# A change to a kernel

A Trainium2 kernel in Tile. Each change is traced through the code before it is run; then its result is given, and at the end why.

## The inputs

From the reference program:

~~~python
D_MODEL = 1024
BATCH = 1
SEQ = 1024
DEPTH = 1
DEC_BATCH = 1
DEC_SEQ = 1024
PAST_LEN = 128
HEAD_DIM = 64
N_HEADS = 8
N_KV = 2
GROUP = N_HEADS // N_KV
ATT_WIDTH = N_HEADS * HEAD_DIM
KV_WIDTH = N_KV * HEAD_DIM
GM_HEADS = 8
GM_HD = 64
GM_WIDTH = GM_HEADS * GM_HD
MIX_WIDTH = ATT_WIDTH + GM_WIDTH
IN_WIDTH = ATT_WIDTH + 2 * KV_WIDTH + 2 * GM_WIDTH
BLK = 128
WINDOW = 128
CHUNK = 128
N_BUCKETS = 32
MAX_DIST = 128
D_FF = int(math.ceil(8 * D_MODEL / 3 / 256) * 256)
EPS = 1e-6
NEG = -1e30
kernel_name = "hymba_style_window_gqa_gmlp_encoder"
_drawn_inputs = setup_inputs
def setup_inputs(seed: int = 0) -> dict:
    key = jax.random.key(seed)
    ks = jax.random.split(key, 20)
    f = jnp.float32
    nrm = lambda k, shape, s: jax.random.normal(k, shape, f) * s
    L = DEPTH
    return {
        "x_prompt": nrm(ks[0], (BATCH, SEQ, D_MODEL), 1.0),
        "x_sample": nrm(ks[1], (DEC_BATCH, DEC_SEQ, D_MODEL), 1.0),
        "rel_bias_table": nrm(ks[2], (N_BUCKETS, N_HEADS), 0.5),
        "norm1": 1.0 + nrm(ks[3], (L, D_MODEL), 0.05),
        "w_in": nrm(ks[4], (L, D_MODEL, IN_WIDTH), D_MODEL ** -0.5),
        "q_gain": 1.0 + nrm(ks[5], (L, HEAD_DIM), 0.05),
        "k_gain": 1.0 + nrm(ks[6], (L, HEAD_DIM), 0.05),
        "sink": nrm(ks[7], (L, N_HEADS), 0.5),
        "v_gain": 1.0 + nrm(ks[8], (L, GM_WIDTH), 0.05),
        "w_s": nrm(ks[9], (L, GM_HEADS, CHUNK, CHUNK), CHUNK ** -0.5),
        "b_s": 1.0 + nrm(ks[10], (L, GM_HEADS, CHUNK), 0.1),
        "attn_out_gain": 1.0 + nrm(ks[11], (L, ATT_WIDTH), 0.05),
        "gmlp_out_gain": 1.0 + nrm(ks[12], (L, GM_WIDTH), 0.05),
        "w_o": nrm(ks[13], (L, MIX_WIDTH, D_MODEL), MIX_WIDTH ** -0.5),
        "norm2": 1.0 + nrm(ks[14], (L, D_MODEL), 0.05),
        "w_gate": nrm(ks[15], (L, D_MODEL, D_FF), D_MODEL ** -0.5),
        "w_up": nrm(ks[16], (L, D_MODEL, D_FF), D_MODEL ** -0.5),
        "w_down": nrm(ks[17], (L, D_FF, D_MODEL), D_FF ** -0.5),
    }
def setup_inputs(seed=0):
    import zlib
    import numpy as np
    out = dict(_drawn_inputs(seed))
    spreads = {}
    factors = {'sink': 64.0, 'v_gain': 3.129, 'b_s': 3.565}
    for name, (base, spread) in spreads.items():
        noise = np.random.default_rng([zlib.crc32(name.encode()), seed]).standard_normal(out[name].shape)
        drawn = base * np.exp(spread * noise) if base else spread * noise
        out[name] = __import__('jax').numpy.asarray(drawn.astype(out[name].dtype))
    for name, factor in factors.items():
        out[name] = (out[name] * factor).astype(out[name].dtype)
    return out
~~~

## The kernel

This version passes the check below.

~~~python
import math
from contextlib import ExitStack
import concourse.bass as bass
import concourse.tile as tile
from concourse import mybir
from concourse.masks import make_identity
from concourse._compat import with_exitstack
F32 = mybir.dt.float32
F32R = mybir.dt.float32r
F16 = mybir.dt.float16
AF = mybir.ActivationFunctionType
ALU = mybir.AluOpType
AX = mybir.AxisListType
P = 128
D = 1024
KD = D // P
NT = 16
TS = 8
NH = 8
NKV = 2
HD = 64
AW = 512
GW = 512
NF = 22
EPS = 1e-6
NEG = -1e30
SQRT_2_PI = math.sqrt(2.0 / math.pi)
GROUP = 4
FG = 2
@with_exitstack
def kernel_body(
    ctx: ExitStack,
    tc: tile.TileContext,
    xn: bass.AP,
    xT: bass.AP,
    w_in: bass.AP,
    w_o: bass.AP,
    wg: bass.AP,
    wu: bass.AP,
    wd: bass.AP,
    wsT: bass.AP,
    bsT: bass.AP,
    g1: bass.AP,
    go: bass.AP,
    n2: bass.AP,
    qg2: bass.AP,
    kg2: bass.AP,
    sink: bass.AP,
    vg: bass.AP,
    tab: bass.AP,
    onehot: bass.AP,
    out: bass.AP,
):
    nc = tc.nc
    cp = ctx.enter_context(tc.tile_pool(name="cp", bufs=1))
    sm = ctx.enter_context(tc.tile_pool(name="sm", bufs=4))
    big = ctx.enter_context(tc.tile_pool(name="big", bufs=4))
    k4p = ctx.enter_context(tc.tile_pool(name="k4p", bufs=1))
    psm = ctx.enter_context(tc.tile_pool(name="psm", bufs=4, space=bass.MemoryType.PSUM))
    psx = ctx.enter_context(tc.tile_pool(name="psx", bufs=4, space=bass.MemoryType.PSUM))
    dr = ctx.enter_context(tc.tile_pool(name="dr", bufs=1, space=bass.MemoryType.DRAM))
    slots = {"L": 10, "M": 8, "XL": 3, "XN": 3, "S": 11}
    def k4(tag, name, shape=(P, D), dt=F32):
        return k4p.tile(list(shape), dt, tag=tag, name=name, bufs=slots[tag])
    def h16(name, shape=(P, KD, 512), dt=F32R):
        return big.tile(list(shape), dt, tag="h16", name=name)
    def small(name, w, bufs=2, dt=F32):
        return sm.tile([P, w], dt, tag=f"s_{name}", name=name, bufs=bufs)
    def mm(name, shape):
        return psm.tile(list(shape), F32, tag="mm", name=name)
    def xx(name, shape):
        return psx.tile(list(shape), F32, tag="xx", name=name)
    def split(hi, lo, src):
        nc.scalar.copy(hi, src)
        nc.vector.tensor_sub(lo, src, hi.bitcast(F32))
    def split_gain(hi, lo, src, gain):
        nc.scalar.mul(hi, src, gain)
        nc.vector.scalar_tensor_tensor(lo, src, gain, hi.bitcast(F32), ALU.mult, ALU.subtract)
    load = nc.sync.dma_start
    store = nc.sync.dma_start
    ident = cp.tile([P, P], F32, name="ident")
    make_identity(nc, ident)
    nhalf = cp.tile([P, 16], F32, name="nhalf")
    nc.gpsimd.memset(nhalf, -0.5)
    phalf = cp.tile([P, 2], F32, name="phalf")
    nc.gpsimd.memset(phalf, 0.5)
    ones = k4("S", "ones", (P, P))
    nc.gpsimd.memset(ones, 1.0)
    def const(name, shape, src):
        t = cp.tile(list(shape), F32, name=name)
        nc.scalar.dma_start(t, src)
        return t
    g1s = const("g1s", [P, KD], g1)
    qgs = const("qgs", [P, 1], qg2)
    kgs = const("kgs", [P, 1], kg2)
    sks = const("sks", [P, NH], sink.to_broadcast([P, NH]))
    gos = const("gos", [P, KD], go)
    bss = const("bss", [P, NH], bsT)
    qg8 = cp.tile([P, 1], F32, name="qg8")
    nc.vector.tensor_scalar_mul(qg8, qgs, 1.0 / math.sqrt(HD))
    def rsqrt_mean(name, ms, w, eps):
        t = small(name + "_e", w)
        nc.vector.tensor_scalar_add(t, ms, eps)
        r = small(name + "_r", w)
        nc.gpsimd.tensor_tensor(r, t, nhalf[:, :w], ALU.pow)
        return r
    mix_a = [dr.tile([P, AW], F32, name=f"mix_a{t}") for t in range(NT)]
    mix_g = [dr.tile([P, GW], F32, name=f"mix_g{t}") for t in range(NT)]
    x1_d = [dr.tile([P, D], F32, name=f"x1_d{t}") for t in range(NT)]
    t_d = [[dr.tile([P, 4, 512], F32, name=f"t_d{s}_{i}") for i in range(7)] for s in range(2)]
    act_d = [dr.tile([P, NF // 2, 2, 512], F32, name=f"act_d{i}") for i in range(7)]
    wt_d = [dr.tile([P, NF // 2, 512], F32, name=f"wt_d{i}") for i in range(2)]
    SKEW = 640
    row_d = dr.tile([NH, P * SKEW + P], F32, name="row_d")
    rstd1 = [cp.tile([P, 1], F32, name=f"rstd1_{t}") for t in range(NT)]
    w_in_v = w_in.rearrange("(k p) c -> p k c", p=P)
    wq_hi = h16("wq_hi")
    wq_lo = h16("wq_lo")
    wkv = h16("wkv", (P, 2, KD, 256))
    hT = {}
    def split_x(t):
        st = k4("XL", f"xs{t}", (P, KD, P))
        load(st, xT[t])
        hi = k4("S", f"xh{t}", (P, KD, P), F32R)
        lo = k4("S", f"xl{t}", (P, KD, P), F32R)
        split(hi, lo, st)
        hT[t] = lambda k, hi=hi, lo=lo: (hi[:, k, :], lo[:, k, :])
    def calc_rstd1(t):
        xt = k4("XN", f"xn{t}")
        load(xt, xn[t])
        ms = small("x_ms", 1)
        nc.scalar.activation(xt, xt, AF.Square, scale=1.0 / 32.0, accum_out=ms)
        e = small("x_e", 1)
        nc.vector.tensor_scalar_add(e, ms, EPS)
        nc.gpsimd.tensor_tensor(rstd1[t], e, nhalf[:, :1], ALU.pow)
    def mm3(ps, x, w_hi, w_lo, first, last):
        xh, xl = x
        nc.tensor.matmul(ps, xh, w_hi, start=first, stop=False)
        nc.tensor.matmul(ps, xh, w_lo, start=False, stop=False)
        nc.tensor.matmul(ps, xl, w_hi, start=False, stop=last)
    def load_wq(k):
        st = k4("XN", f"wq{k}", (P, AW))
        load(st, w_in_v[:, k, 0:AW])
        split_gain(wq_hi[:, k, :], wq_lo[:, k, :], st, g1s[:, k : k + 1])
    def load_wkv(k0):
        st = k4("XN", f"wkv{k0}", (P, 4, 256))
        load(st, w_in_v[:, k0 : k0 + 4, AW : AW + 256])
        for j in range(4):
            k = k0 + j
            split_gain(wkv[:, 0, k, :], wkv[:, 1, k, :], st[:, j, :], g1s[:, k : k + 1])
    pq0 = [mm(f"pq{t}", [P, AW]) for t in range(GROUP)]
    his, los = [], []
    for k in range(KD):
        load_wq(k)
        if k % 2 == 0:
            st = k4("XL", f"xs_s{k}", (P, 2, GROUP, P))
            lo = k4("L", f"xl_s{k}", (P, 2, GROUP, P), F32R)
            hi = k4("M", f"xh_s{k}", (P, 2, GROUP, P), F32R)
            his.append(hi)
            los.append(lo)
        j = k % 2
        load(st[:, j], xT[0:GROUP, :, k, :].rearrange("t p j -> p t j"))
        split(hi[:, j], lo[:, j], st[:, j])
        for t in range(GROUP):
            mm3(pq0[t], (hi[:, j, t, :], lo[:, j, t, :]), wq_hi[:, k, :], wq_lo[:, k, :], k == 0, k == KD - 1)
    for t in range(GROUP):
        hT[t] = lambda k, t=t: (his[k // 2][:, k % 2, t, :], los[k // 2][:, k % 2, t, :])
    for k0 in (0, 4):
        load_wkv(k0)
    tabs = cp.tile([NKV * 16 + 1, NH], F32, name="tabs")
    nc.gpsimd.memset(tabs, NEG)
    nc.scalar.dma_start(tabs[0:32, :], tab)
    oh = k4("S", "oh", (33, 512))
    nc.scalar.dma_start(oh, onehot)
    ps_row = xx("ps_row", [NH, 512])
    nc.tensor.matmul(ps_row, tabs, oh, start=True, stop=True)
    rows = k4("S", "rows", (NH, 512))
    nc.vector.tensor_copy(rows, ps_row)
    store(
        bass.AP(
            tensor=row_d.tensor,
            offset=row_d.offset,
            ap=[[P * SKEW + P, NH], [SKEW + 1, P], [1, 512]],
        ),
        rows[:, None, :].to_broadcast([NH, P, 512]),
    )
    bias = h16("bias", (P, NH, 384), F32)
    load(
        bias,
        bass.AP(
            tensor=row_d.tensor,
            offset=row_d.offset + 127,
            ap=[[SKEW, P], [P * SKEW + P, NH], [1, 384]],
        ),
    )
    junk = k4("S", "junk", (P, KD, P))
    vss = cp.tile([P, 2], F32, name="vss")
    nc.gpsimd.memset(vss, 0.0)
    nc.scalar.activation(junk, wkv[:, 0, :, P:256].bitcast(F32), AF.Square, accum_out=vss[:, 0:1])
    ps_v = xx("ps_v", [P, 2])
    nc.tensor.matmul(ps_v, ones, vss, start=True, stop=True)
    vtot = cp.tile([P, 1], F32, name="vtot")
    nc.vector.tensor_scalar_add(vtot, ps_v[:, 0:1], 1e-37)
    sv = cp.tile([P, 1], F32, name="sv")
    isv = cp.tile([P, 1], F32, name="isv")
    nc.gpsimd.tensor_tensor(sv, vtot, nhalf[:, :1], ALU.pow)
    nc.gpsimd.tensor_tensor(isv, vtot, phalf[:, :1], ALU.pow)
    nc.vector.tensor_scalar_mul(sv, sv, 512.0)
    nc.vector.tensor_scalar_mul(isv, isv, 1.0 / 512.0)
    kT = {}
    vS = {}
    def seq_tiles(s):
        kT[s] = [[k4("L", f"k{c}{s}_{v}", (P, TS * P), F32R) for v in range(NKV)] for c in "hl"]
        vS[s] = k4("L", f"v{s}", (P, TS, 2, P), F16)
    qT = {}
    live = {}
    def proj_pieces(t):
        s, i = divmod(t, TS)
        if t < GROUP:
            pq = pq0[t]
        else:
            pq = mm(f"pq{t}", [P, AW])
            for k in range(KD):
                mm3(pq, hT[t](k), wq_hi[:, k, :], wq_lo[:, k, :], k == 0, k == KD - 1)
                yield
        r1 = rstd1[t]
        qk = k4("S", f"qk{t}")
        live[t] = qk
        nc.scalar.mul(qk[:, 0:AW], pq, r1)
        pkv = mm(f"pkv{t}", [P, 256])
        for k in range(KD):
            mm3(pkv, hT[t](k), wkv[:, 0, k, :], wkv[:, 1, k, :], k == 0, k == KD - 1)
            if k % 2:
                yield
        nc.scalar.mul(qk[:, AW : AW + P], pkv[:, 0:P], r1)
        rs = small("rs", 1)
        nc.vector.tensor_mul(rs, r1, sv)
        nc.scalar.mul(vS[s][:, i, 0, :], pkv[:, P:256], rs)
        nc.vector.scalar_tensor_tensor(
            vS[s][:, i, 1, :], pkv[:, P:256], rs, vS[s][:, i, 0, :], ALU.mult, ALU.subtract
        )
        yield
    def qk_norm(t):
        qk = live[t]
        sq = k4("XN", f"sq{t}")
        nc.scalar.activation(sq[:, 0:640], qk[:, 0:640], AF.Square, scale=0.125)
        ss = small("qk_ss", 10)
        nc.vector.tensor_reduce(ss, sq[:, 0:640].rearrange("p (h d) -> p h d", d=HD), AX.X, ALU.add)
        live[t] = (qk, rsqrt_mean("qk", ss, 10, EPS))
    def qk_scale(t):
        qk, rqk = live[t]
        kd = qk[:, 640:896].rearrange("p (v c d) -> p v c d", v=NKV, c=2)
        nc.vector.tensor_tensor(
            kd,
            qk[:, AW : AW + P].rearrange("p (v d) -> p v d", v=NKV)[:, :, None, :].to_broadcast([P, NKV, 2, HD]),
            rqk[:, 8:10][:, :, None, None].to_broadcast([P, NKV, 2, HD]),
            ALU.mult,
        )
        qd = qk[:, 0:AW].rearrange("p (h d) -> p h d", h=NH)
        nc.vector.tensor_tensor(qd, qd, rqk[:, 0:8][:, :, None].to_broadcast([P, NH, HD]), ALU.mult)
    def qk_transpose(t):
        s, i = divmod(t, TS)
        qk = live.pop(t)[0]
        pk = mm(f"pk{t}", [P, NKV, P])
        for v in range(NKV):
            nc.tensor.transpose(pk[:, v, :], qk[:, 640 + v * P : 640 + (v + 1) * P], ident)
        for v in range(NKV):
            split_gain(
                kT[s][0][v][:, i * P : (i + 1) * P],
                kT[s][1][v][:, i * P : (i + 1) * P],
                pk[:, v, :],
                kgs,
            )
        qt = k4("S", f"qt{t}", (P, NH, P), F32R)
        pt = mm(f"pt{t}", [P, NH // 2, P])
        for j in range(NH // 2):
            nc.tensor.transpose(pt[:, j, :], qk[:, j * P : (j + 1) * P], ident)
        pairs = qt.rearrange("p (a b) t -> p a b t", b=2)
        for b in range(2):
            rows, other = slice(b * HD, b * HD + HD), slice((1 - b) * HD, (2 - b) * HD)
            nc.scalar.mul(pairs[rows, :, b, :], pt[rows], qg8[rows])
            nc.vector.scalar_tensor_tensor(
                pairs[other, :, b, :], pt[rows], qg8[rows], pairs[rows, :, b, :].bitcast(F32), ALU.mult, ALU.subtract
            )
        qT[t] = qt
    class Attn:
        def __init__(self, t):
            self.t = t
            self.s, self.i = divmod(t, TS)
            self.lo_b, hi_b = max(self.i - 1, 0), min(self.i + 1, TS - 1)
            self.nb = hi_b - self.lo_b + 1
            self.W = self.nb * P
            self.off = (self.lo_b - self.i + 1) * P
            self.mx = small("mx", NH)
            self.sums = small("sums", NH)
            self.prs = {}
            self.pTs = {}
        def scores(self, h):
            t, W = self.t, self.W
            hp, j = divmod(h, 2)
            if j == 0:
                self.prs[hp] = k4("M", f"sc{t}_{hp}", (P, 2, 384))
            sc = self.prs[hp]
            v = h // 4
            ps = xx(f"ps{t}_{h}", [P, 384])
            keys = slice(self.lo_b * P, self.lo_b * P + W)
            nc.tensor.matmul(ps[:, :W], qT[t][:, h, :], kT[self.s][0][v][:, keys], start=True, stop=False)
            nc.tensor.matmul(ps[:, :W], qT[t][:, h, :], kT[self.s][1][v][:, keys], start=False, stop=True)
            nc.vector.tensor_tensor_reduce(
                out=sc[:, j, :W],
                in0=ps[:, :W],
                in1=bias[:, h, self.off : self.off + W],
                scale=1.0,
                scalar=NEG,
                op0=ALU.add,
                op1=ALU.max,
                accum_out=self.mx[:, h : h + 1],
            )
            if j == 1:
                nm = small("nm", 2)
                nc.vector.tensor_scalar_mul(nm, self.mx[:, h - 1 : h + 1], -1.0)
                for j in range(2):
                    nc.scalar.activation(
                        sc[:, j, :W],
                        sc[:, j, :W],
                        AF.Exp,
                        bias=nm[:, j : j + 1],
                        accum_out=self.sums[:, h - 1 + j : h + j],
                    )
        def norm(self):
            ab = small("ab", 16)
            m = small("m", NH)
            nc.vector.tensor_max(m, self.mx, sks)
            nc.vector.tensor_sub(ab[:, 0:8], self.mx, m)
            nc.vector.tensor_sub(ab[:, 8:16], sks, m)
            nc.scalar.activation(ab, ab, AF.Exp)
            self.ab = ab
        def norm2(self):
            ab = self.ab
            den = small("den", NH)
            nc.vector.tensor_mul(den, self.sums, ab[:, 0:8])
            nc.vector.tensor_add(den, den, ab[:, 8:16])
            nc.vector.reciprocal(den, den)
            self.f = small("f", NH)
            nc.vector.scalar_tensor_tensor(self.f, ab[:, 0:8], isv, den, ALU.mult, ALU.mult)
        def turn(self, h):
            t, W = self.t, self.W
            if h % 2 == 0:
                self.pT = k4("M", f"pT{t}_{h}", (P, 2, 2, 384), F16)
            sc = self.prs[h // 2]
            pt = xx(f"ptr{t}_{h}", [P, 384])
            for b in range(self.nb):
                nc.tensor.transpose(pt[:, b * P : (b + 1) * P], sc[:, h % 2, b * P : (b + 1) * P], ident)
            pT = self.pT[:, h % 2]
            nc.scalar.copy(pT[:, 0, :W], pt[:, :W])
            nc.vector.tensor_sub(pT[:, 1, :W], pt[:, :W], pT[:, 0, :W])
            self.pTs[h] = pT
        def pv(self, h):
            if h == 0:
                self.po = mm(f"po{self.t}", [P, NH, HD])
            pT = self.pTs.pop(h)
            v = h // 4
            for b in range(self.nb):
                vh = vS[self.s][:, self.lo_b + b, 0, v * HD : (v + 1) * HD]
                vl = vS[self.s][:, self.lo_b + b, 1, v * HD : (v + 1) * HD]
                bs = slice(b * P, (b + 1) * P)
                nc.tensor.matmul(self.po[:, h, :], pT[:, 0, bs], vh, start=b == 0, stop=False)
                nc.tensor.matmul(self.po[:, h, :], pT[:, 0, bs], vl, start=False, stop=False)
                nc.tensor.matmul(self.po[:, h, :], pT[:, 1, bs], vh, start=False, stop=b == self.nb - 1)
        def finish(self):
            t = self.t
            o = k4("S", f"o{t}", (P, 2, AW))
            nc.vector.tensor_tensor(
                o[:, 0].rearrange("p (h d) -> p h d", h=NH),
                self.po,
                self.f[:, :, None].to_broadcast([P, NH, HD]),
                ALU.mult,
            )
            ms = small("a_ms", 1)
            nc.scalar.activation(o[:, 1], o[:, 0], AF.Square, scale=1.0 / math.sqrt(AW), accum_out=ms)
            self.o, self.ra = o, rsqrt_mean("a", ms, 1, EPS)
        def finish2(self):
            o = self.o
            nc.vector.tensor_scalar_mul(o[:, 0], o[:, 0], self.ra)
            store(mix_a[self.t], o[:, 0])
    wgl = {}
    def load_gw(nm_, c0):
        hi = h16(f"w{nm_}_hi")
        lo = h16(f"w{nm_}_lo")
        wgl[nm_] = (hi, lo)
        for k0 in range(0, KD, 2):
            st = k4("XL", f"st{nm_}{k0}", (P, 2, 512))
            load(st, w_in_v[:, k0 : k0 + 2, c0 : c0 + 512])
            for j in range(2):
                k = k0 + j
                split_gain(hi[:, k, :], lo[:, k, :], st[:, j, :], g1s[:, k : k + 1])
    pxg = {}
    def gm_pieces(t, z):
        nm_ = ("gv", "gu")[z]
        if z == 0:
            pxg[t] = k4("S", f"xg{t}", (P, 2, GW))
        ps = mm(f"p{nm_}{t}", [P, GW])
        for k in range(KD):
            mm3(ps, hT[t](k), wgl[nm_][0][:, k, :], wgl[nm_][1][:, k, :], k == 0, k == KD - 1)
            yield
        nc.scalar.mul(pxg[t][:, z], ps, rstd1[t])
        yield
    def run(it, n=None):
        while n is None or n > 0:
            if next(it, "end") == "end":
                return False
            if n is not None:
                n -= 1
        return True
    seq_tiles(0)
    for t in range(GROUP):
        calc_rstd1(t)
    for t in range(GROUP):
        run(proj_pieces(t))
        qk_norm(t)
        if t >= 1:
            qk_scale(t - 1)
            qk_transpose(t - 1)
    split_x(GROUP)
    calc_rstd1(GROUP)
    prev = done = None
    for n in range(NT + 1):
        if n + 4 == TS:
            seq_tiles(1)
        nxt = n + 3
        filler = iter(())
        if n == NT - 3:
            load_gw("gv", 1280)
        if GROUP <= nxt < NT:
            filler = proj_pieces(nxt)
        elif n in (NT - 2, NT - 1):
            filler = gm_pieces(n - (NT - 2), 0)
        cur = Attn(n) if n < NT else None
        for h in range(NH):
            if prev is not None:
                prev.turn(h)
            if cur is not None:
                cur.scores(h)
            run(filler, 2)
            if prev is not None and h > 0:
                prev.pv(h - 1)
            if h == 1:
                if prev is not None:
                    prev.norm2()
                if GROUP - 1 <= nxt - 1 < NT:
                    qk_scale(nxt - 1)
            if h == 2 and done is not None:
                done.finish2()
            if h == 3 and GROUP - 1 <= nxt - 1 < NT:
                qk_transpose(nxt - 1)
            if h == 4 and n >= 1:
                if nxt + 1 < NT:
                    split_x(nxt + 1)
                    calc_rstd1(nxt + 1)
                elif nxt + 1 < NT + 2:
                    split_x(nxt + 1 - NT)
        run(filler)
        if GROUP <= nxt < NT:
            qk_norm(nxt)
        if cur is not None:
            cur.norm()
        if prev is not None:
            prev.pv(NH - 1)
            prev.finish()
        if cur is not None:
            qT.pop(n - 1, None)
        prev, done = cur, prev
    done.finish2()
    load_gw("gu", 768)
    ws_hi = k4("L", "ws_hi", (P, NH, P), F32R)
    ws_lo = k4("L", "ws_lo", (P, NH, P), F32R)
    st = k4("XL", "ws_st", (P, NH, P))
    load(st, wsT)
    split(ws_hi, ws_lo, st)
    vgs = k4("XN", "vgs", (P, GW))
    nc.scalar.dma_start(vgs, vg.to_broadcast([P, GW]))
    grp = {}
    def gm_chain(t):
        gi, c = divmod(t, GROUP)
        if c == 0:
            grp[gi] = (
                [k4("L", f"u{gi}_{c}", (P, 2, GW)) for c in range(2)],
                [k4("L", f"vh{gi}_{c}", (P, 4, GROUP, HD), F32R) for c in range(2)],
                [k4("L", f"vl{gi}_{c}", (P, 4, GROUP, HD), F32R) for c in range(2)],
            )
        us, vh, vl = grp[gi]
        xg = pxg.pop(t)
        tt = k4("S", f"tt{t}", (P, 2, GW))
        nc.scalar.activation(tt, xg, AF.Square)
        nc.vector.tensor_scalar(tt, tt, 0.044715 * SQRT_2_PI, SQRT_2_PI, ALU.mult, ALU.add)
        nc.vector.tensor_mul(tt, tt, xg)
        nc.scalar.activation(tt, tt, AF.Tanh)
        u2 = us[c // 2][:, c % 2, :]
        nc.vector.scalar_tensor_tensor(xg[:, 0], tt[:, 0], 1.0, xg[:, 0], ALU.add, ALU.mult)
        nc.vector.scalar_tensor_tensor(u2, tt[:, 1], 1.0, xg[:, 1], ALU.add, ALU.mult)
        ms = small("v_ms", 1)
        nc.scalar.activation(tt[:, 0], xg[:, 0], AF.Square, scale=1.0 / math.sqrt(GW), accum_out=ms)
        rv = rsqrt_mean("v", ms, 1, 4.0 * EPS)
        nc.vector.scalar_tensor_tensor(xg[:, 0], xg[:, 0], rv, vgs, ALU.mult, ALU.mult)
        for z in range(2):
            src = xg[:, 0, z * 256 : (z + 1) * 256].rearrange("p (h d) -> p h d", h=4)
            split(vh[z][:, :, c, :], vl[z][:, :, c, :], src)
    def gm_group(gi):
        us, vh, vl = grp[gi]
        for h in range(NH):
            ps = xx(f"sg{gi}_{h}", [P, GROUP, HD])
            z, j = divmod(h, 4)
            vhh, vll = vh[z][:, j], vl[z][:, j]
            nc.tensor.matmul(ps, ws_hi[:, h, :], vhh, start=True, stop=False)
            nc.tensor.matmul(ps, ws_hi[:, h, :], vll, start=False, stop=False)
            nc.tensor.matmul(ps, ws_lo[:, h, :], vhh, start=False, stop=True)
            for c2 in range(2):
                u2 = us[c2][:, :, h * HD : (h + 1) * HD]
                nc.vector.scalar_tensor_tensor(
                    u2, ps[:, c2 * 2 : c2 * 2 + 2, :], bss[:, h : h + 1], u2, ALU.add, ALU.mult
                )
        for c in range(GROUP):
            t = gi * GROUP + c
            g = us[c // 2][:, c % 2, :]
            jk = k4("S", f"gj{t}", (P, GW))
            ms = small("g_ms", 1)
            nc.scalar.activation(jk, g, AF.Square, scale=1.0 / math.sqrt(GW), accum_out=ms)
            rg = rsqrt_mean("g", ms, 1, 4.0 * EPS)
            nc.vector.tensor_scalar_mul(jk, g, rg)
            store(mix_g[t], jk)
    wo_hi, wo_lo = [], []
    def load_wo(k):
        tag = "M" if k < 4 else "L"
        lo = k4(tag, f"wol{k}", (P, D), F32R)
        st = k4("XN", f"wos{k}")
        load(st, w_o[k * P : (k + 1) * P, :])
        hi = k4(tag, f"woh{k}", (P, D), F32R)
        split_gain(hi, lo, st, gos[:, k : k + 1])
        wo_hi.append(hi)
        wo_lo.append(lo)
    for t in range(NT):
        if t + 1 < NT and t >= 1:
            split_x(t + 1)
        if t >= 2:
            run(gm_pieces(t, 0))
        if t >= 4 and t % GROUP == 0:
            gm_group(t // GROUP - 1)
        run(gm_pieces(t, 1))
        if 8 <= t < 12:
            load_wo(t - 8)
        gm_chain(t)
    n2b = k4("S", "n2b")
    nc.scalar.dma_start(n2b, n2.to_broadcast([P, D]))
    h2 = {}
    st_b = {}
    def o_turn(t):
        mx_ = k4("XL", f"mix{t}")
        load(mx_[:, 0:AW], mix_a[t])
        load(mx_[:, AW:D], mix_g[t])
        xt = k4("XN", f"xr{t}")
        load(xt, xn[t])
        mh = k4("S", f"mh{t}", (P, KD, P), F32R)
        ml = k4("S", f"ml{t}", (P, KD, P), F32R)
        for z in range(2):
            pt = xx(f"pm{t}_{z}", [P, 4, P])
            for j in range(4):
                k = z * 4 + j
                nc.tensor.transpose(pt[:, j, :], mx_[:, k * P : (k + 1) * P], ident)
            split(mh[:, z * 4 : z * 4 + 4, :], ml[:, z * 4 : z * 4 + 4, :], pt)
        st_b[t] = (xt, mh, ml)
    def o_proj(t):
        xt, mh, ml = st_b[t]
        pss = [mm(f"pw{t}_{z}", [P, 512]) for z in range(2)]
        for k0 in (0, 4):
            for z in range(2):
                sl = slice(z * 512, (z + 1) * 512)
                for k in range(k0, k0 + 4):
                    mm3(pss[z], (mh[:, k, :], ml[:, k, :]), wo_hi[k][:, sl], wo_lo[k][:, sl], k == 0, k == KD - 1)
        for z in range(2):
            sl = slice(z * 512, (z + 1) * 512)
            nc.vector.tensor_add(xt[:, sl], pss[z], xt[:, sl])
        store(x1_d[t], xt)
        xs = k4("S", f"xs{t}")
        ms = small("x1_ms", 1)
        nc.scalar.activation(xs, xt, AF.Square, scale=1.0 / 32.0, accum_out=ms)
        r2 = rsqrt_mean("x1", ms, 1, EPS)
        nc.vector.scalar_tensor_tensor(xs, xt, r2, n2b, ALU.mult, ALU.mult)
        st_b[t] = xs
    hfs = {}
    def o_h2(t):
        s, i = divmod(t, TS)
        half, q = divmod(i, 4)
        xs = st_b.pop(t)
        hf = k4("S", f"hf{t}", (P, KD, P))
        for z in range(2):
            pt = xx(f"ph{t}_{z}", [P, 4, P])
            for j in range(4):
                k = z * 4 + j
                nc.tensor.transpose(pt[:, j, :], xs[:, k * P : (k + 1) * P], ident)
            nc.scalar.copy(hf[:, z * 4 : z * 4 + 4, :], pt)
        cs = slice(q * P, (q + 1) * P)
        if half == 0:
            hfs[t] = hf
            store(t_d[s][B11][:, :, cs], hf[:, 0:4, :])
            store(t_d[s][B21][:, :, cs], hf[:, 4:8, :])
            return
        h0 = hfs.pop(t - 4)
        b11, b21, b12, b22 = h0[:, 0:4, :], h0[:, 4:8, :], hf[:, 0:4, :], hf[:, 4:8, :]
        store(t_d[s][B22][:, :, cs], b22)
        ta = k4("L", f"ta{t}", (P, 2, 4, P))
        tb = k4("L", f"tb{t}", (P, 2, 4, P))
        nc.vector.tensor_sub(ta[:, 0], b12, b11)
        nc.vector.tensor_sub(ta[:, 1], b22, ta[:, 0])
        nc.vector.tensor_sub(tb[:, 0], b22, b12)
        nc.vector.tensor_sub(tb[:, 1], b21, ta[:, 1])
        for op, src in ((T1, ta[:, 0]), (T2, ta[:, 1]), (T3, tb[:, 0]), (T4, tb[:, 1])):
            store(t_d[s][op][:, :, cs], src)
    B11, T2, B21, T3, T1, T4, B22 = range(7)
    tops = [None] * 7
    def load_top(s, i):
        if i < 4:
            tile_ = h16(f"top{s}_{i}", (P, 2, 4, 512))
            parts = [(tile_[:, 0, 2 * z : 2 * z + 2, :], tile_[:, 1, 2 * z : 2 * z + 2, :]) for z in range(2)]
        else:
            parts = []
            for z in range(2):
                tag = "XN" if i == 6 and z == 1 else "L"
                parts.append(tuple(k4(tag, f"top{s}_{i}_{z}{c}", (P, 2, 512), F32R) for c in "hl"))
        for z in range(2):
            st = k4("XL", f"tst{s}_{i}_{z}", (P, 2, 512))
            load(st, t_d[s][i][:, 2 * z : 2 * z + 2, :])
            split(parts[z][0], parts[z][1], st)
        tops[i] = lambda k: (parts[k // 2][0][:, k % 2, :], parts[k // 2][1][:, k % 2, :])
    o_turn(0)
    gm_group(NT // GROUP - 1)
    for k in range(4, 8):
        load_wo(k)
    order = [s * TS + q + 4 * h for s in range(2) for q in range(4) for h in range(2)]
    o_turn(order[1])
    for n, t in enumerate(order):
        o_proj(t)
        if n + 2 < NT:
            o_turn(order[n + 2])
        if n >= 1:
            o_h2(order[n - 1])
        if 9 <= n < 13:
            load_top(0, n - 9)
    o_h2(order[-1])
    for i in range(4, 7):
        load_top(0, i)
    raws, wops, ssum = {}, {}, {}
    mats = [(s, p, m) for s in range(2) for p in range(NF // 2) for m in range(2)]
    def load_raw(key):
        s, p, m = key
        w = (wg, wu)[m]
        raws[key] = []
        for c in range(2):
            r = k4("XL", f"raw{s}_{p}_{m}_{c}", (P, KD, P))
            load(r, w[2 * p + c])
            raws[key].append(r)
    def prep_op(key, i):
        nm = "_".join(map(str, key))
        r0, r1 = raws[key]
        a11, a12, a21, a22 = r0[:, 0:4, :], r0[:, 4:8, :], r1[:, 0:4, :], r1[:, 4:8, :]
        if i == 1:
            ssum[key] = k4("S", f"ss{nm}", (P, 2, 4, P))
            nc.vector.tensor_add(ssum[key][:, 0], a21, a22)
            nc.vector.tensor_sub(ssum[key][:, 1], ssum[key][:, 0], a11)
        elif i == 3:
            s3 = k4("S", f"st{nm}", (P, 2, 4, P))
            nc.vector.tensor_sub(s3[:, 0], a11, a21)
            nc.vector.tensor_sub(s3[:, 1], a12, ssum[key][:, 1])
            ssum[key, 1] = s3
        src = (
            a11,
            i == 1 and ssum[key][:, 1],
            a12,
            i == 3 and ssum[key, 1][:, 0],
            i == 4 and ssum[key][:, 0],
            a22,
            i == 6 and ssum[key, 1][:, 1],
        )[i]
        op = k4("M", f"op{nm}_{i}", (P, 2, 4, P), F32R)
        split(op[:, 0], op[:, 1], src)
        wops[key, i] = op
    def product(key, i, ps, first, last):
        op = wops.pop((key, i))
        for k in range(4):
            th, tl = tops[i](k)
            more = dict(skip_group_check=not first)
            nc.tensor.matmul(ps, op[:, 0, k, :], th, start=first and k == 0, stop=False, **more)
            nc.tensor.matmul(ps, op[:, 0, k, :], tl, start=False, stop=False, **more)
            nc.tensor.matmul(ps, op[:, 1, k, :], th, start=False, stop=last and k == 3, **more)
    gates = {}
    def matrix(key, nxt):
        s, p, m = key
        nm = "_".join(map(str, key))
        bank = (mm, xx)[m]
        if m == 0:
            gates[s, p] = [k4("S", f"g{s}_{p}_{c}", (P, 2, 512)) for c in range(2)]
        g0, g1 = gates[s, p]
        ua = k4("S", f"ua{nm}", (P, 2, 512))
        ub = k4("S", f"ub{nm}", (P, 2, 512))
        u2, p7, p5 = ua[:, 0], ub[:, 0], ub[:, 1]
        def prep(i):
            if nxt is not None:
                prep_op(nxt, i)
        def gate(dst, src):
            nc.scalar.activation(dst, src, AF.Silu)
        def up(g, src):
            nc.vector.tensor_mul(g, src, g)
        out_ = gate if m == 0 else up
        pa = bank(f"pa{nm}", [P, 512])
        product(key, 0, pa, True, True)
        nc.scalar.copy(u2, pa)
        prep(0)
        pb = bank(f"pb{nm}", [P, 512])
        product(key, 1, pb, True, True)
        prep(1)
        nc.vector.tensor_add(u2, pb, u2)
        product(key, 2, pa, False, True)
        out_(g0[:, 0], pa)
        prep(2)
        pc = bank(f"pc{nm}", [P, 512])
        product(key, 3, pc, True, True)
        nc.scalar.copy(p7, pc)
        prep(3)
        pd = bank(f"pd{nm}", [P, 512])
        product(key, 4, pd, True, True)
        nc.scalar.copy(p5, pd)
        prep(4)
        nc.vector.tensor_add(p7, p7, u2)
        product(key, 5, pc, False, True)
        c21, c12, c22 = (g1[:, 0], g0[:, 1], g1[:, 1]) if m == 0 else (ua[:, 1], u2, p7)
        nc.vector.tensor_add(c21, pc, u2)
        out_(g1[:, 0], c21)
        prep(5)
        product(key, 6, pd, False, True)
        nc.vector.tensor_add(c22, p7, p5)
        out_(g1[:, 1], c22)
        prep(6)
        nc.vector.tensor_add(c12, pd, u2)
        out_(g0[:, 1], c12)
        if m == 1:
            del gates[s, p]
            sa = k4("S", f"sa{s}_{p}", (P, 2, 512))
            sb = k4("S", f"sb{s}_{p}", (P, 2, 512))
            nc.vector.tensor_add(sa[:, 0], g0[:, 1], g1[:, 1])
            nc.vector.tensor_sub(sa[:, 1], sa[:, 0], g0[:, 0])
            nc.vector.tensor_sub(sb[:, 0], g0[:, 0], g0[:, 1])
            nc.vector.tensor_sub(sb[:, 1], g1[:, 0], sa[:, 1])
            acts = (g0[:, 0], sa[:, 1], g1[:, 0], sb[:, 0], sa[:, 0], g1[:, 1], sb[:, 1])
            for i, a in enumerate(acts):
                store(act_d[i][:, p, s, :], a)
    load_raw(mats[0])
    for i in range(7):
        prep_op(mats[0], i)
    for n, key in enumerate(mats):
        nxt = mats[n + 1] if n + 1 < len(mats) else None
        if nxt is not None:
            load_raw(nxt)
        matrix(key, nxt)
        if n == len(mats) // 2 - 1:
            for i in range(7):
                load_top(1, i)
    wsrc = {}
    def wd_block(p, j, z):
        c = 2 * p + j
        return wd[c * P : (c + 1) * P, z * 512 : (z + 1) * 512]
    def down_prep(i, p):
        st = k4("XL", f"as{i}_{p}", (P, 2, 512))
        load(st, act_d[i][:, p])
        ah = k4("S", f"ah{i}_{p}", (P, 2, 512), F32R)
        al = k4("S", f"al{i}_{p}", (P, 2, 512), F32R)
        wa = k4("XN", f"wa{i}_{p}", (P, 2, 512))
        w, x = wa[:, 0], wa[:, 1]
        if i == 0:
            load(w, wd_block(p, 0, 0))
        elif i == 2:
            load(w, wd_block(p, 1, 0))
        elif i == 6:
            load(w, wd_block(p, 1, 1))
        elif i == 1:
            wb = k4("L", f"wb{i}_{p}", (P, 512))
            load(x, wd_block(p, 0, 1))
            load(wb, wd_block(p, 0, 0))
            load(w, wd_block(p, 1, 1))
            nc.vector.tensor_sub(x, x, wb)
            store(wt_d[0][:, p, :], x)
            nc.vector.tensor_sub(w, w, x)
            store(wt_d[1][:, p, :], w)
        elif i == 3:
            load(w, wd_block(p, 1, 1))
            load(x, wd_block(p, 0, 1))
            nc.vector.tensor_sub(w, w, x)
        elif i == 4:
            load(w, wt_d[0][:, p, :])
        elif i == 5:
            load(w, wd_block(p, 1, 0))
            load(x, wt_d[1][:, p, :])
            nc.vector.tensor_sub(w, w, x)
        wop = k4("M", f"wop{i}_{p}", (P, 2, 512), F32R)
        split(wop[:, 0], wop[:, 1], w)
        split(ah, al, st)
        return ah, al, wop
    def down_mm(banks, ops, first, last, more):
        ah, al, wop = ops
        for b in range(8):
            s, q = divmod(b, 4)
            cs = slice(q * P, (q + 1) * P)
            ps = banks[b]
            kw = dict(skip_group_check=more)
            nc.tensor.matmul(ps, ah[:, s, cs], wop[:, 0], start=first, stop=False, **kw)
            nc.tensor.matmul(ps, ah[:, s, cs], wop[:, 1], start=False, stop=False, **kw)
            nc.tensor.matmul(ps, al[:, s, cs], wop[:, 0], start=False, stop=last, **kw)
    def x1_block(b, h, z, nm):
        s, q = divmod(b, 4)
        t = s * TS + h * 4 + q
        y = k4("L", f"y{nm}_{b}", (P, 512))
        sl = slice(z * 512, (z + 1) * 512)
        load(y, x1_d[t][:, sl])
        return y, out[t][:, sl]
    ub = h16("ub", (P, 8, 512), F32)
    vb = h16("vb", (P, 8, 512), F32)
    plan = [0, 2, 1, 3, 5, 4, 6]
    steps = [(i, p) for i in plan for p in range(NF // 2)]
    ready = down_prep(*steps[0])
    banks = None
    for n, (i, p) in enumerate(steps):
        ops = ready
        if n + 1 < len(steps):
            ready = down_prep(*steps[n + 1])
        more = i in (2, 5, 6)
        if p == 0 and not more:
            banks = [(mm, xx)[b // 4](f"pd{i}_{b}", [P, 512]) for b in range(8)]
        down_mm(banks, ops, p == 0 and not more, p == NF // 2 - 1, more)
        if p < NF // 2 - 1:
            continue
        for b in range(8):
            u, v, ps = ub[:, b], vb[:, b], banks[b]
            if i == 0:
                nc.scalar.copy(u, ps)
            elif i == 1:
                nc.vector.tensor_add(u, ps, u)
            elif i == 3:
                nc.vector.tensor_add(v, ps, u)
            else:
                h, z = {2: (0, 0), 5: (1, 0), 4: (1, 1), 6: (0, 1)}[i]
                y, dst = x1_block(b, h, z, i)
                if i in (5, 6):
                    nc.vector.tensor_add(y, y, u)
                elif i == 4:
                    nc.vector.tensor_add(y, y, v)
                nc.vector.tensor_add(y, ps, y)
                store(dst, y)
_OUT_SHAPE = (NT, P, D)
def _bucket_onehot():
    import numpy as np
    rel = np.arange(512) - 255
    half, exact, md = 16, 8, 128
    ret = (rel > 0).astype(np.int32) * half
    n = np.abs(rel)
    large = exact + (
        np.log(np.maximum(n, 1).astype(np.float32) / exact) / np.log(md / exact) * (half - exact)
    ).astype(np.int32)
    large = np.minimum(large, half - 1)
    b = ret + np.where(n < exact, n, large)
    oh = np.zeros((33, 512), np.float32)
    band = n <= 128
    oh[b[band], np.nonzero(band)[0]] = 1.0
    oh[32, ~band] = 1.0
    return oh
def _layout(inputs):
    import numpy as np
    a = {k: np.asarray(v) for k, v in inputs.items()}
    x = np.concatenate([a["x_prompt"], a["x_sample"]], axis=1).reshape(NT, P, D)
    xT = x.reshape(NT, P, KD, P).transpose(0, 3, 2, 1)
    def cols(w):
        return w[0].reshape(KD, P, NF, P).transpose(2, 1, 0, 3)
    def per_part(v):
        return v.reshape(-1, P).T
    arrays = [
        ("xn", x),
        ("xT", xT),
        ("w_in", a["w_in"][0]),
        ("w_o", a["w_o"][0]),
        ("wg", cols(a["w_gate"])),
        ("wu", cols(a["w_up"])),
        ("wd", a["w_down"][0]),
        ("wsT", a["w_s"][0].transpose(2, 0, 1)),
        ("bsT", a["b_s"][0].T),
        ("g1", per_part(a["norm1"])),
        ("go", per_part(np.concatenate([a["attn_out_gain"], a["gmlp_out_gain"]], axis=1))),
        ("n2", a["norm2"].reshape(1, D)),
        ("qg2", np.concatenate([a["q_gain"]] * 2, axis=1).reshape(P, 1)),
        ("kg2", np.concatenate([a["k_gain"]] * 2, axis=1).reshape(P, 1)),
        ("sink", a["sink"].reshape(1, NH)),
        ("vg", a["v_gain"].reshape(1, GW)),
        ("tab", a["rel_bias_table"]),
        ("onehot", _bucket_onehot()),
    ]
    return [(n, np.ascontiguousarray(v)) for n, v in arrays]
def kernel(**inputs):
    import concourse.bacc as _bacc
    import concourse.tile as _tile
    from concourse import mybir as _mybir
    from concourse.bass_utils import run_bass_kernel_spmd as _run
    nc = _bacc.Bacc("TRN2", target_bir_lowering=False, num_devices=1)
    arrays, args = {}, []
    for name, a in _layout(inputs):
        arrays[f"in_{name}_dram"] = a
        args.append(
            nc.dram_tensor(f"in_{name}_dram", a.shape, _mybir.dt.from_np(a.dtype), kind="ExternalInput").ap()
        )
    args.append(nc.dram_tensor("out_0_dram", _OUT_SHAPE, F32, kind="ExternalOutput").ap())
    with _tile.TileContext(nc) as tc:
        kernel_body(tc, *args)
    r = _run(nc, [arrays], core_ids=[0])
    y = r.results[0]["out_0_dram"].reshape(2, 1, TS * P, D)
    return y[0], y[1]
~~~

## The check

Each version is built for the chip and then run in the instruction-level simulator with its race detector on. The run must end, and the outputs must be finite and agree with the reference within bounds. A version can fail by a data race, a semaphore race, a deadlock, NaN or inf, wrong values, a read of memory that it has not written, or a refusal by the build. The simulator fills memory that was never written with NaN and refuses most reads of bytes that still belong to an earlier tile. Tile gives a tile its slot at its first write; tiles of one tag take their slots in the order in which the code first writes them, while other ready work may be reordered; a deadlock over slots is found when the kernel is built. The race detector takes semaphore waits and drains, with what follows from them, as order. Queue order serves between TensorE's matmuls and transposes, except in the row-tile case below; on another engine it does not order a compute instruction's write after an earlier compute instruction's read, whatever the distance. It also counts as data races, when nothing orders them, two engines on one PSUM bank and 32-partition quadrant, reads included; two matmuls from different row tiles of one tiling mode into one bank and quadrant; and two Pool instructions in which different Q7 cores both read or both write the same 16 partitions, the cores being counted from each operand's start partition. A wait on an engine's compute instruction covers its earlier compute instructions. Most reads of SBUF or PSUM bytes last written under another tensor's name are refused, padding included.

## Change 1, to the kernel above

~~~diff
--- before.py
+++ after.py
@@ -59,7 +59,7 @@
     psm = ctx.enter_context(tc.tile_pool(name="psm", bufs=4, space=bass.MemoryType.PSUM))
     psx = ctx.enter_context(tc.tile_pool(name="psx", bufs=4, space=bass.MemoryType.PSUM))
     dr = ctx.enter_context(tc.tile_pool(name="dr", bufs=1, space=bass.MemoryType.DRAM))
-    slots = {"L": 10, "M": 8, "XL": 3, "XN": 3, "S": 11}
+    slots = {"L": 12, "M": 8, "XL": 3, "XN": 3, "S": 9}
     def k4(tag, name, shape=(P, D), dt=F32):
         return k4p.tile(list(shape), dt, tag=tag, name=name, bufs=slots[tag])
     def h16(name, shape=(P, KD, 512), dt=F32R):
@@ -109,7 +109,6 @@
     x1_d = [dr.tile([P, D], F32, name=f"x1_d{t}") for t in range(NT)]
     t_d = [[dr.tile([P, 4, 512], F32, name=f"t_d{s}_{i}") for i in range(7)] for s in range(2)]
     act_d = [dr.tile([P, NF // 2, 2, 512], F32, name=f"act_d{i}") for i in range(7)]
-    wt_d = [dr.tile([P, NF // 2, 512], F32, name=f"wt_d{i}") for i in range(2)]
     SKEW = 640
     row_d = dr.tile([NH, P * SKEW + P], F32, name="row_d")
     rstd1 = [cp.tile([P, 1], F32, name=f"rstd1_{t}") for t in range(NT)]
@@ -369,7 +368,7 @@
                 nc.tensor.matmul(self.po[:, h, :], pT[:, 1, bs], vh, start=False, stop=b == self.nb - 1)
         def finish(self):
             t = self.t
-            o = k4("S", f"o{t}", (P, 2, AW))
+            o = k4("L", f"o{t}", (P, 2, AW))
             nc.vector.tensor_tensor(
                 o[:, 0].rearrange("p (h d) -> p h d", h=NH),
                 self.po,
@@ -591,7 +590,7 @@
         s, i = divmod(t, TS)
         half, q = divmod(i, 4)
         xs = st_b.pop(t)
-        hf = k4("S", f"hf{t}", (P, KD, P))
+        hf = k4("L", f"hf{t}", (P, KD, P))
         for z in range(2):
             pt = xx(f"ph{t}_{z}", [P, 4, P])
             for j in range(4):
@@ -624,10 +623,9 @@
         else:
             parts = []
             for z in range(2):
-                tag = "XN" if i == 6 and z == 1 else "L"
-                parts.append(tuple(k4(tag, f"top{s}_{i}_{z}{c}", (P, 2, 512), F32R) for c in "hl"))
+                parts.append(tuple(k4("L", f"top{s}_{i}_{z}{c}", (P, 2, 512), F32R) for c in "hl"))
         for z in range(2):
-            st = k4("XL", f"tst{s}_{i}_{z}", (P, 2, 512))
+            st = k4("XN", f"tst{s}_{i}_{z}", (P, 2, 512))
             load(st, t_d[s][i][:, 2 * z : 2 * z + 2, :])
             split(parts[z][0], parts[z][1], st)
         tops[i] = lambda k: (parts[k // 2][0][:, k % 2, :], parts[k // 2][1][:, k % 2, :])
@@ -637,17 +635,6 @@
         load_wo(k)
     order = [s * TS + q + 4 * h for s in range(2) for q in range(4) for h in range(2)]
     o_turn(order[1])
-    for n, t in enumerate(order):
-        o_proj(t)
-        if n + 2 < NT:
-            o_turn(order[n + 2])
-        if n >= 1:
-            o_h2(order[n - 1])
-        if 9 <= n < 13:
-            load_top(0, n - 9)
-    o_h2(order[-1])
-    for i in range(4, 7):
-        load_top(0, i)
     raws, wops, ssum = {}, {}, {}
     mats = [(s, p, m) for s in range(2) for p in range(NF // 2) for m in range(2)]
     def load_raw(key):
@@ -752,9 +739,21 @@
             acts = (g0[:, 0], sa[:, 1], g1[:, 0], sb[:, 0], sa[:, 0], g1[:, 1], sb[:, 1])
             for i, a in enumerate(acts):
                 store(act_d[i][:, p, s, :], a)
-    load_raw(mats[0])
+    for n, t in enumerate(order):
+        if n == NT - 1:
+            load_raw(mats[0])
+        o_proj(t)
+        if n + 2 < NT:
+            o_turn(order[n + 2])
+        if n >= 1:
+            o_h2(order[n - 1])
+        if 9 <= n < 13:
+            load_top(0, n - 9)
     for i in range(7):
         prep_op(mats[0], i)
+        if i >= 4:
+            load_top(0, i)
+    o_h2(order[-1])
     for n, key in enumerate(mats):
         nxt = mats[n + 1] if n + 1 < len(mats) else None
         if nxt is not None:
@@ -763,42 +762,39 @@
         if n == len(mats) // 2 - 1:
             for i in range(7):
                 load_top(1, i)
-    wsrc = {}
-    def wd_block(p, j, z):
-        c = 2 * p + j
-        return wd[c * P : (c + 1) * P, z * 512 : (z + 1) * 512]
+    wds = []
+    def load_wd(p):
+        if p < 4:
+            if p % 2 == 0:
+                wds.append(h16(f"wd{p}", (P, 2, 2, 2, 512), F32))
+                wds.append(wds[-1])
+            blk = wds[p][:, p % 2]
+            parts = [blk[:, 0], blk[:, 1]]
+        else:
+            parts = [k4("L", f"wd{p}_{j}", (P, 2, 512)) for j in range(2)]
+        for j in range(2):
+            c = 2 * p + j
+            load(parts[j], wd[c * P : (c + 1) * P, :].rearrange("p (z d) -> p z d", z=2))
+        wblk[p] = parts
+    wblk = {}
     def down_prep(i, p):
         st = k4("XL", f"as{i}_{p}", (P, 2, 512))
         load(st, act_d[i][:, p])
+        if i == 0:
+            load_wd(p)
+        x1, x2 = wblk[p][0][:, 0], wblk[p][0][:, 1]
+        x3, x4 = wblk[p][1][:, 0], wblk[p][1][:, 1]
         ah = k4("S", f"ah{i}_{p}", (P, 2, 512), F32R)
         al = k4("S", f"al{i}_{p}", (P, 2, 512), F32R)
-        wa = k4("XN", f"wa{i}_{p}", (P, 2, 512))
-        w, x = wa[:, 0], wa[:, 1]
-        if i == 0:
-            load(w, wd_block(p, 0, 0))
-        elif i == 2:
-            load(w, wd_block(p, 1, 0))
-        elif i == 6:
-            load(w, wd_block(p, 1, 1))
-        elif i == 1:
-            wb = k4("L", f"wb{i}_{p}", (P, 512))
-            load(x, wd_block(p, 0, 1))
-            load(wb, wd_block(p, 0, 0))
-            load(w, wd_block(p, 1, 1))
-            nc.vector.tensor_sub(x, x, wb)
-            store(wt_d[0][:, p, :], x)
-            nc.vector.tensor_sub(w, w, x)
-            store(wt_d[1][:, p, :], w)
+        w = {0: x1, 2: x3, 3: x2, 5: x3, 4: x1, 6: x4}.get(i)
+        if i == 1:
+            wt = k4("M", f"wt{p}", (P, 512))
+            w = wt
+            nc.vector.tensor_sub(x1, x2, x1)
+            nc.vector.tensor_sub(w, x4, x1)
+            nc.vector.tensor_sub(x3, x3, w)
         elif i == 3:
-            load(w, wd_block(p, 1, 1))
-            load(x, wd_block(p, 0, 1))
-            nc.vector.tensor_sub(w, w, x)
-        elif i == 4:
-            load(w, wt_d[0][:, p, :])
-        elif i == 5:
-            load(w, wd_block(p, 1, 0))
-            load(x, wt_d[1][:, p, :])
-            nc.vector.tensor_sub(w, w, x)
+            nc.vector.tensor_sub(w, x4, x2)
         wop = k4("M", f"wop{i}_{p}", (P, 2, 512), F32R)
         split(wop[:, 0], wop[:, 1], w)
         split(ah, al, st)
@@ -816,7 +812,7 @@
     def x1_block(b, h, z, nm):
         s, q = divmod(b, 4)
         t = s * TS + h * 4 + q
-        y = k4("L", f"y{nm}_{b}", (P, 512))
+        y = k4("XN", f"y{nm}_{b}", (P, 512))
         sl = slice(z * 512, (z + 1) * 512)
         load(y, x1_d[t][:, sl])
         return y, out[t][:, sl]
~~~

### Trace

1. Hunks in order.
- `slots`: tag L 10 to 12, tag S 11 to 9.
- `wt_d` DRAM tiles removed.
- `o` in `finish`: tag S to L.
- `hf` in `o_h2`: tag S to L.
- `load_top`: all parts for i >= 4 on tag L; staging `tst` from XL to XN.
- The `o_proj` loop moves below `matrix`'s definition. `load_raw(mats[0])` comes at n = 15. `load_top(0, 4..6)` goes inside the `prep_op` loop, and `o_h2(order[-1])` comes after that loop.
- `load_wd` keeps `wd` resident: p < 4 on tag h16, p >= 4 on tag L, two tiles each. `down_prep` works in place; `wt` on tag M.
- `y` in `x1_block`: tag L to XN.

2. Space. Every L and S tile is at most 4 KiB per partition. The slot sum was 10+8+3+3+11 = 35 and is now 12+8+3+3+9 = 35. The new h16 tile is 2·2·2·512·4 = 16384 bytes, the same as `(P, KD, 512)`. The SBUF total is unchanged.

3. Does the moved `o_h2(order[-1])` still precede what reads its stores?
- `order` = 0,4,1,5,2,6,3,7,8,12,9,13,10,14,11,15, so `order[-1]` = 15: s = 1, half = 1, q = 3. It stores only into `t_d[1]`.
- `load_top(0, i)` reads `t_d[0]`. Its last writer is `o_h2(7)`, issued at n = 8, and the first `load_top(0, 0)` is at n = 9.
- `load_top(1, i)` comes at n = 21 of `mats`, after `o_h2(15)`.
- The DRAM order holds.

4. How many L tiles are alive at the hand-over into the FFN?
- In the loop: `wol`/`woh` for k = 4..7 are 8 tiles, read until `o_proj(15)`. Add `hf` of half 0, `hf` of half 1, `ta` and `tb`: 8 + 4 = 12. That fits exactly. Each group ends with its stores before the next group needs slots.
- At n = 15: `o_proj(15)` is the last reader of the 8 `wo` tiles. `o_h2(11)` writes `hf11` (half 0) and runs `hfs[t] = hf`.
- `hf11` is read again in `o_h2(15)` through `h0 = hfs.pop(t - 4)`, by `tensor_sub(ta[:, 0], b12, b11)` and `tensor_sub(tb[:, 1], b21, ta[:, 1])`.
- Next in code order, `load_top(0, 4)`, `(0, 5)` and `(0, 6)` each create 2 (z) × 2 ("hl") = 4 L tiles, 12 in all. Before the change, i = 6, z = 1 went to XN, which gave 10 tiles in 10 slots, with `hf` on S.
- First-write order on tag L: `hf11`, top4 ×4, top5 ×4, top6 ×4, `hf15`, `ta15`, `tb15`.

5. Slot count along that order.
- `hf11` holds 1 slot. The first 11 top tiles take the other 11.
- The twelfth, `top0_6_1l`, needs a free slot.
- Could `hf11` free one? Its release needs the subtractions in `o_h2(15)`. Those read `hf15` and write `ta15` and `tb15`, three L tiles first written after all 12 top tiles. So `hf11` cannot be released before `top0_6_1l` is written.
- Could a top tile free one? `tops[i]` is read by `product(key, i, ...)` in every matrix with s = 0, n = 0..21. The last reader of top0_4 is `product(mats[21], 4, pd, ...)`.
- That product needs `wops[mats[21], 4]`, an M tile.
- Op (mats[0], 6) is read by `product(mats[0], 6, pd, False, True)`. That product reads `tl` for k = 2, 3, which is `parts[1][1]`, the tile `top0_6_1l`.
- Top0_5 is last read in matrix 21 too, and top0_6 is held behind the same product.
- The cycle: `top0_6_1l` waits for an L slot. Every holder waits on `top0_6_1l`, either through the tag order (`hf11`) or through `product(mats[0], 6)` (the tops). No schedule breaks it, since 13 tiles must be alive in 12 slots.

6. A second count on L, in the down projection.
- `plan` starts with i = 0, and `load_wd(p)` runs for p = 0..10. For p = 4..10 that is 7 × 2 = 14 L tiles against 12 slots.
- `wblk[p]` is read again in passes 2, 1, 3, 5, 4 and 6. The last read of `wd4_1` (x4) is at step (6, 4), and the last read of `wd4_0` (x1) is at step (4, 4).
- The 13th tile, `wd10_0`, is needed by `split` in `down_prep(0, 10)`. Its `wop` is an M tile ordered before every `wop` of the later passes.
- So no `wd` tile can be released first. This is an independent cycle, later in the program than step 5.

7. Tag h16 in the down projection: `ub` and `vb` are named first but get slots at their first write. `wd0`, `wd2`, `ub`, `vb` make 4 tiles for `bufs=4`, once the s = 1 tops are released. This tag fits.

8. In-place algebra, in plan order 0, 2, 1, 3, 5, 4, 6.
- Pass 0 uses x1 = block (0,0), and pass 2 uses x3 = block (1,0), both still unmodified.
- Pass 1 sets x1 = x2 − x1 (the old `wt_d[0]`), w = x4 − x1 (the old `wt_d[1]`) and x3 = x3 − w (the old pass 5 operand).
- Pass 3 sets x2 = x4 − x2. Passes 5, 4 and 6 read x3, x1 and x4.
- Each operand matches the removed code. All are SBUF fp32 on VectorE starting at partition 0, and each is written by the DMA in `load_wd` before its first read.

9. Tag S at 9 in `matrix`.
- With m = 1: `g0`, `g1`, `ua`, `ub`, `ssum` and `s3` of the next key, then `sa` and `sb`. That is about 8 alive, within 9.
- In attention, `qt` for three to four tiles, `qk` for two and `xh`/`xl` pairs share 9 slots now that `o` has left. This count is tight and is not run to the end, because step 5 already decides.
- `o` on L: kT and vS give 10 tiles once both sequences are alive and `los` is released, plus two `o` tiles, 12.

10. Tags XN and XL. `tst` joins `xr` tiles on XN: `xr` for two tiles ahead plus one `tst` that the following `split` frees, within 3. `load_raw` takes 2 XL slots at n = 15, when the `mix` tiles are finished. `y` on XN is written, stored and released one at a time.

11. Weighing. The arithmetic and DRAM ordering hold. Step 5 gives 13 live L tiles for 12 slots, and step 6 gives 14 for 12. Both are cycles over slots, certain on every schedule, and step 5 is met first. A shortage on S would be the same class of failure. The forecast is a slot deadlock reported when the kernel is built.

Verdict before the run: it deadlocks (chance of passing: 2 in 100).

### Result

The version deadlocked.

~~~text
DeadlockException: Deadlock detected!
Tile top0_6_1l_8325 (needed by I-8333, InstTensorTensor from kernel.py::75) is waiting for a slot of tag 'L' of pool 'k4p' (bufs=12); all of that tag's slots are held by hf11_8256, top0_4_0h_8292, top0_4_0l_8293, top0_4_1h_8294, top0_4_1l_8295, top0_5_0h_8307, top0_5_0l_8308, top0_5_1h_8309, top0_5_1l_8310, top0_6_0h_8322, top0_6_0l_8323, top0_6_1h_8324.
Tile top1_0_11449 (needed by I-11452, InstTensorCopy from kernel.py::74) is waiting for a slot of tag 'h16' of pool 'big' (bufs=4); all of that tag's slots are held by top0_0_7664, top0_1_7779, top0_2_7885, top0_3_8000.
Tile raw0_2_0_1_8776 (needed by I-8777, InstDMACopy from kernel.py::646) is waiting for a slot of tag 'XL' of pool 'k4p' (bufs=3); all of that tag's slots are held by raw0_1_1_0_8639, raw0_1_1_1_8641, raw0_2_0_0_8774.
Tile pd0_1_0_8720 (needed by I-8721, InstMatmult from kernel.py::678) is waiting for a slot of tag 'mm' of pool 'psm' (bufs=4); all of that tag's slots are held by pa0_1_0_8647, pb0_1_0_8664, pc0_1_0_8700, pd0_0_0_8439.
If the tiles on a line above must be live at the same time, raise bufs= for their tag or give some of them another tag.
  line 912, in kernel: with _tile.TileContext(nc) as tc:
~~~

## Trying a fix

Step 5 found it: `top0_6_1l_8325` waits while `hf11_8256` and eleven tops fill tag L's `bufs=12`. A repair must release `hf11` before the twelfth top. Step 6 found the hidden second shortage, 14 `wd` tiles for 12 slots; two need another tag.

~~~diff
--- before.py
+++ after.py
@@ -750,9 +750,9 @@
         if 9 <= n < 13:
             load_top(0, n - 9)
+    o_h2(order[-1])
     for i in range(7):
         prep_op(mats[0], i)
         if i >= 4:
             load_top(0, i)
-    o_h2(order[-1])
     for n, key in enumerate(mats):
         nxt = mats[n + 1] if n + 1 < len(mats) else None
@@ -772,5 +772,5 @@
             parts = [blk[:, 0], blk[:, 1]]
         else:
-            parts = [k4("L", f"wd{p}_{j}", (P, 2, 512)) for j in range(2)]
+            parts = [k4("L" if p < 10 else "S", f"wd{p}_{j}", (P, 2, 512)) for j in range(2)]
         for j in range(2):
             c = 2 * p + j
~~~

With `o_h2(order[-1])` first, `hf11`, `hf15`, `ta15` and `tb15` are released before the 12 tops need their slots. `wd4` to `wd9` then fill L exactly, and `wd10` takes 2 of 9 S slots, leaving 7 for two steps of `ah` and `al`, which need 4. The tiles are 4 KiB, so space is unchanged. The remaining risk is tag S in `matrix`, about 8 of 9, and the in-place passes, which have not yet run; both counts look sound. Chance of passing: 88 in 100.

The patched version passed the check.

The run confirms that both edits together pass; it was a simulator run, not one on a chip. No run tested the `wd10` edit alone. "A repair must release `hf11` before the twelfth top" is too strong: `hf` on another tag with room would also do. The patch cures the fault. It gives up issuing `load_top(0, 4..6)` and the first `prep_op` calls ahead of `o_h2(order[-1])`. XN, with one `y` needed at a time, could likely hold the two `wd10` tiles instead.

## Why change 1 failed

The rule comes from the check: a tile needs a free slot of its tag at its first write, and tiles of one tag are first written in code order, so a tile whose last reader needs a later tile of the same tag cannot make room for the tiles between.

In the original kernel `hf` sat on S, two top tiles sat on XN, and `o_h2(order[-1])` came before `load_top(0, 4..6)`.

On a chip. The build stops while the instructions are being ordered, so no program exists and nothing reaches a chip.

The trace in hindsight. The forecast was right, and step 5 decided it. One detail of step 8 was false and did not affect the verdict: the pass 1 operand `wt` is first written by `tensor_sub(w, x4, x1)`, not by the DMA in `load_wd`. Step 6's second cycle, 14 `wd` tiles for 12 L slots, is not reported and was not run alone; the patched version does not have it, since it leaves 12 of them on L. Step 9 left the S count in attention open. The patched version keeps S at 9 and puts two `wd` tiles there as well, so 9 slots suffice.

To carry over. When tiles move to another tag, a tag's `bufs` changes, or calls that first write or last read its tiles change order, list that tag's first writes in code order and count the tiles that must be live at once against `bufs`. Include tiles carried in a dict to a later call, above all where that call itself allocates on the same tag.
